# A change to a kernel

A Trainium2 kernel in raw Bass. Each change is traced through the code before it is run; then its result is given, and at the end why.

## The inputs

From the reference program:

~~~python
D_MODEL = 1024
BATCH = 1
SEQ = 256
DEPTH = 1
N_MEM = 256
EPS = 1e-5
NEG = -1e30
BIG = 1e30
N_HEADS_A = 8
N_KV_A = 2
HG_A = N_HEADS_A // N_KV_A
DH_A = 64
CMP_BLOCK = 32
CMP_STRIDE = 16
SUB_PER_CMP = CMP_BLOCK // CMP_STRIDE
SLC_BLOCK = 64
SUB_PER_SLC = SLC_BLOCK // CMP_STRIDE
N_SEL = 16
WINDOW = 512
PHI_HIDDEN = 128
Q_BLOCK = 64
N_HEADS_B = 4
DH_B = 128
CONV_K = 4
CHUNK = 64
NSA_Q = N_HEADS_A * DH_A
NSA_KV = N_KV_A * DH_A
NSA_GATES = 3 * N_HEADS_A
M_INNER = N_HEADS_B * DH_B
IN_COLS = NSA_Q + 6 * NSA_KV + NSA_GATES + 2 * M_INNER + 2 * N_HEADS_B + 2 * D_MODEL
N_HEADS_X = 4
DH_X = D_MODEL // N_HEADS_X
N_EXPERTS = 32
TOP_K = 4
D_FF = D_MODEL
SWIGLU_LIMIT = 7.0
SWIGLU_ALPHA = 1.702
MOE_BLOCK = 256
kernel_name = 'hybrid_nsa_mlstm_moe_block'
~~~

The reference program's inputs, by name, type and shape:

~~~text
x: float32 [1, 256, 1024]
mem: float32 [1, 256, 1024]
g_mix: float32 [1, 1024]
w_in: float32 [1, 1024, 4384]
pe_cmp_k: float32 [1, 32, 64]
pe_cmp_v: float32 [1, 32, 64]
w_phi1_k: float32 [1, 2048, 128]
w_phi2_k: float32 [1, 128, 64]
w_phi1_v: float32 [1, 2048, 128]
w_phi2_v: float32 [1, 128, 64]
w_conv: float32 [1, 4, 512]
b_conv: float32 [1, 512]
w_q_m: float32 [1, 4, 128, 128]
w_k_m: float32 [1, 4, 128, 128]
w_v_m: float32 [1, 4, 128, 128]
b_i: float32 [1, 4]
b_f: float32 [1, 4]
mh_gain: float32 [1, 512]
skip_m: float32 [1, 512]
w_up_a: float32 [1, 512, 1024]
w_up_b: float32 [1, 512, 1024]
w_o_mix: float32 [1, 1024, 1024]
g_x: float32 [1, 1024]
g_mem: float32 [1, 1024]
w_q_x: float32 [1, 1024, 1024]
w_k_x: float32 [1, 1024, 1024]
w_v_x: float32 [1, 1024, 1024]
w_o_x: float32 [1, 1024, 1024]
g_ffn: float32 [1, 1024]
w_router: float32 [1, 1024, 32]
b_router: float32 [1, 32]
w_gu: float32 [1, 32, 1024, 2048]
b_gu: float32 [1, 32, 2048]
w_down: float32 [1, 32, 1024, 1024]
b_down: float32 [1, 32, 1024]
g_final: float32 [1024]
~~~

## The kernel

This version passes the check below. Parts that the changes do not touch are left out, as marked.

~~~python
from contextlib import ExitStack
import concourse.bass as bass
from concourse import mybir
F32 = mybir.dt.float32
I32 = mybir.dt.int32
ALU = mybir.AluOpType
ACT = mybir.ActivationFunctionType
AX = mybir.AxisListType
P = 128
T = 256
TT = T // P
D = 1024
C = D // P
EPS = 1e-5
NEG = -1e30
HA, DA = 8, 64
PAIRS = HA // 2
CMP_BLOCK, CMP_STRIDE = 32, 16
NCMP = T // CMP_STRIDE - 1
CW = 16
HM, DM = 4, 128
HX = 4
NE, TOPK = 32, 4
SLOTS = 64
MORE = T // SLOTS - 1
NBLK = NE + T * TOPK // SLOTS - 1
BCOL = 48
# ... lines 28 to 34 left out
GW = XM0 - KW0
GCOL = GW + 2 * HM
R_MIX, R_X, R_MEM, R_FFN, R_BC, R_WC, R_GAIN, R_SKIP, R_PEK, R_PEV = 0, 8, 16, 24, 32, 36, 52, 56, 64, 96
SLOT_N = 6
# ... lines 39 to 45 stand in the diff
DMAS = {"kwg": 2, "phik": 2, "phiv": 2}
EXPERT_PIECES = ["gu0", "gu1", "gu2", "gu3", "dn0", "dn1"]
HEADS = 3
FILL = [("ga", n) for n in range(4)] + [("gb", n) for n in range(4)] + \
       [("kx", n) for n in range(4)] + [("vx", n) for n in range(4)]
# ... lines 51 to 57 stand in the diff
            g += [f"ta{h - 1}", f"tb{h - 1}"]
# ... lines 59 to 78 left out
    g += [f"ox{HX - 1}"]
# ... lines 80 to 86 stand in the diff
        at[name] = (b, uses[b])
        uses[b] += 1
    return at
AT = placed_groups()
YB = 0
GBK, UBK, XBK, ZBK = 4, 5, 6, 7
def program(nc, A, out):
    ctx = ExitStack()
    with ctx:
        def sb(name, shape, dt=F32):
            return ctx.enter_context(nc.sbuf_tensor(name, shape, dt))
        def sem(name):
            return ctx.enter_context(nc.semaphore(name))
# ... lines 100 to 122 stand in the diff
        mv = sb("mv", [P, TT, HM, DM + 4])
        vrow = sb("vrow", [P, P])
        vT = sb("vT", [P, P])
        w2 = sb("w2", [P, 2, DA])
        ident = sb("ident", [P, P])
# ... lines 128 to 133 left out
        def small(n):
            small_at[0] += n
            assert small_at[0] <= 512
            return sm[:, small_at[0] - n:small_at[0]]
        ss, msq, std, rstd = small(8), small(8), small(8), small(8)
# ... lines 139 to 154 left out
        cst2 = small(16)
        lnm = small(8)
# ... lines 157 to 169 stand in the diff
        wm = r_kx[:, 0:3 * HM * DM].rearrange("p (k h e) -> p k h e", k=3, h=HM)
        sga = r_ga[:].rearrange("p (c t) -> p c t", c=C)
# ... lines 172 to 180 left out
        gmix = kcvc[0:C, 0, 0:P]
        so = r_so[:].rearrange("p (t d) -> p t d", t=TT)
        xm = r_xm.rearrange("p (h t) -> p h t", h=HM)
# ... lines 184 to 187 left out
        blocks = r_dm[:, 0:2 * CMP_BLOCK * NCMP].rearrange("p (k s j) -> p k s j", k=2, s=CMP_BLOCK)
# ... lines 189 to 194 stand in the diff
        junk = {"mix": r_hT, "mem": r_memT, "x": r_xs, "ffn": r_xs}
        lg = r_gb[:, 0:64].rearrange("p (t e) -> p t e", t=TT)
        lgm = r_gb[:, 64:128].rearrange("p (t e) -> p t e", t=TT)
        top = r_gb[:, 128:144].rearrange("p (t e) -> p t e", t=TT)
        mask = r_gb[:, 144:208].rearrange("p (t e) -> p t e", t=TT)
        gexp = r_gb[:, 208:272].rearrange("p (t e) -> p t e", t=TT)
        gate = r_gb[:, 272:336].rearrange("p (t e) -> p t e", t=TT)
        gsum = r_gb[:, 336:340]
# ... lines 203 to 205 left out
        cnt = r_gb[0:NE, 864:865]
# ... lines 207 to 209 left out
        rank = r_gb[0:NE, 928:928 + MORE]
# ... lines 211 to 218 left out
        lge = r_gb[:, 1608:1672].rearrange("p (t e) -> p t e", t=TT)
        pos_b = r_q[:, 0:TT * BCOL].rearrange("p (t b) -> p t b", t=TT)
        gate_b = r_q[:, TT * BCOL:2 * TT * BCOL].rearrange("p (t b) -> p t b", t=TT)
        iota_s = r_q[:, 256:256 + 2 * SLOTS]
        cur = r_q[:, 400:400 + SLOTS]
# ... lines 224 to 235 stand in the diff
        scat = r_dm[:, 512:768]
        loaded = [sem(f"loaded{i}") for i in range(SLOT_N)]
        freed = [sem(f"freed{i}") for i in range(SLOT_N)]
# ... lines 239 to 245 stand in the diff
        odd_freed = [sem(f"odd_freed{j}") for j in range(HEADS)]
        consts, p_chain = sem("consts"), sem("p_chain")
        v_chain, a_chain = sem("v_chain"), sem("a_chain")
        sq_done, msq_ready = sem("sq_done"), sem("msq_ready")
        std_ready, xs_ready = sem("std_ready"), sem("xs_ready")
        gate_e, blk_ready, gelu_in = sem("gate_e"), sem("blk_ready"), sem("gelu_in")
        gelu_e, gelu_done = sem("gelu_e"), sem("gelu_done")
        fabs_ready, softp_ready = sem("fabs_ready"), sem("softp_ready")
        rows_ready, em_done = sem("rows_ready"), sem("em_done")
        conv_ready, silu_e, xc_ready = sem("conv_ready"), sem("silu_e"), sem("xc_ready")
        cm_in, cm_e, cm_done = sem("cm_in"), sem("cm_e"), sem("cm_done")
        s_max, s_exp = sem("s_max"), sem("s_exp")
        s_fac, s_prob = sem("s_fac"), sem("s_prob")
# ... lines 259 to 265 stand in the diff
        g_limited, sig_done, h_ready = sem("g_limited"), sem("sig_done"), sem("h_ready")
        cur_ready, ht_done, hT_ready, g_chain = sem("cur_ready"), sem("ht_done"), sem("hT_ready"), sem("g_chain")
        pt_done, scat_ready = sem("pt_done"), sem("scat_ready")
        yslot_ready, scattered = sem("yslot_ready"), sem("scattered")
        fin_sq, fin_v, fin_std = sem("fin_sq"), sem("fin_v"), sem("fin_std")
        out_ready, out_sem = sem("out_ready"), sem("out_sem")
# ... lines 272 to 278 left out
        def bank(name):
            return ps[:, AT[name][0], :]
        def drained_of(eng, name):
            b, turn = AT[name]
            eng.wait_ge(drained[b], turn + 1)
        def filled_of(eng, name):
            b, turn = AT[name]
            eng.wait_ge(filled[b], turn + 1)
        def is_block(i, n):
            return isinstance(i, int) and i == n
        def wslot(name, rows_, width):
            return ring[:, slot_of[name], 0:rows_ * width].rearrange("p (c n) -> p c n", c=rows_)
# ... lines 291 to 306 stand in the diff
                if n >= SLOT_N:
                    filled_of(sp, LAST_USE[PIECES[n - SLOT_N]])
# ... lines 309 to 331 left out
                else:
                    src = {"kx": "w_k_x", "vx": "w_v_x", "om": "w_o_mix", "qx": "w_q_x", "ox": "w_o_x"}[name[:2]]
                    a = 512 * int(name[2])
                    pairs = [(w8, cols(A[src], a, a + 512))]
# ... lines 336 to 341 stand in the diff
            sp.wait_ge(vrow_clear, 1)
            for name, r, n in (("g_x", R_X, C), ("g_mem", R_MEM, C), ("g_ffn", R_FFN, C),
                               ("b_conv", R_BC, HM), ("mh_gain", R_GAIN, HM), ("skip_m", R_SKIP, HM)):
                sp.dma_start(vrow[r:r + n, :], A[name][0].rearrange("(c p) -> c p", p=P)).then_inc(vec_loaded, 16)
            sp.dma_start(vrow[R_WC:R_WC + 4 * HM, :], A["w_conv"][0].rearrange("r (c p) -> (r c) p", p=P))\
                .then_inc(vec_loaded, 16)
            for r, name in ((R_PEK, "pe_cmp_k"), (R_PEV, "pe_cmp_v")):
                for g in range(2):
                    sp.dma_start(vrow[r:r + CMP_BLOCK, g * DA:(g + 1) * DA], A[name][0]).then_inc(vec_loaded, 16)
# ... lines 351 to 362 left out
            def expert_piece(e, j):
                name = EXPERT_PIECES[j]
                s = eslot[name]
                if j < 4:
                    dst, src = ring[:, s].rearrange("p (k n) -> p k n", k=2), gu_dram[e, j]
                else:
                    dst, src = ring[:, s].rearrange("p (k n) -> p k n", k=4), dn_dram[e, j - 4]
                sp.dma_start(dst, src).then_inc(loaded[s], 16)
            def first_block(part):
                for j in part:
# ... lines 373 to 384 stand in the diff
                    expert_piece(p * 2, j)
            def others(i):
                for j in range(HEADS, 6):
                    sp.wait_ge(freed[eslot[EXPERT_PIECES[j]]], i)
# ... lines 389 to 395 left out
            filled_of(sp, "ox3")
# ... lines 397 to 403 stand in the diff
            even_heads(1)
# ... lines 405 to 431 left out
        def _(pool):
            count = [0]
            def link(ins):
                count[0] += 1
                ins.then_inc(p_chain, 1)
                pool.wait_ge(p_chain, count[0])
# ... lines 438 to 446 left out
            link(pool.affine_select(out=ident[:], in_=ident[:], compare_op=ALU.not_equal, fill=1.0, base=0,
                                    pattern=[[-1, P]], channel_multiplier=1))
            pool.affine_select(out=causal[:, P:T], in_=causal[:, P:T], compare_op=ALU.is_ge, fill=NEG, base=0,
# ... lines 450 to 455 stand in the diff
                last = pool.affine_select(out=mmaskc[:, t], in_=ones[:, 0:CW], compare_op=ALU.is_ge, fill=0.0,
                                          base=P * t - (CMP_BLOCK - 1), pattern=[[-CMP_STRIDE, CW]],
                                          channel_multiplier=1)
            last.then_inc(consts, 1)
            filled_of(pool, "pv3")
            pool.dma_start(x_tok, A["x"][0].rearrange("(t p) d -> p t d", p=P)).then_inc(x_again, 16)
            filled_of(pool, "om1_1")
            for q in range(4):
# ... lines 464 to 469 stand in the diff
            pool.iota(idx16, pattern=[[1, 16]], base=0, channel_multiplier=0, allow_small_or_imprecise_dtypes=True)
            pool.iota(eidx, pattern=[[0, 2]], base=0, channel_multiplier=1, allow_small_or_imprecise_dtypes=True)
# ... lines 472 to 474 left out
            for q in range(4):
                link(pool.affine_select(out=blksel4[:, 0:NE], in_=blksel4[:, 0:NE], compare_op=ALU.not_equal, fill=1.0,
                                        base=-q * NE, pattern=[[-1, NE]], channel_multiplier=1))
# ... lines 478 to 483 left out
        def _(act):
            count = [0]
            def link(ins):
                count[0] += 1
                ins.then_inc(a_chain, 1)
                act.wait_ge(a_chain, count[0])
            def squares(n, name, src, prefix=None):
                for t in range(TT):
                    if prefix:
                        drained_of(act, f"{prefix}0_{t}")
                        drained_of(act, f"{prefix}1_{t}")
                    nc.scalar.activation(junk[name][:, t * D:(t + 1) * D], src[:, t], ACT.Square,
                                         accum_out=ss[:, 2 * n + t:2 * n + t + 1]).then_inc(sq_done, 1)
                act.wait_ge(msq_ready, n + 1)
                nc.scalar.activation(std[:, 2 * n:2 * n + 2], msq[:, 2 * n:2 * n + 2], ACT.Sqrt).then_inc(std_ready, 1)
            def gained(name, dst, g0, n):
                filled_of(act, name)
                b, _ = AT[name]
                for j in range(2):
                    last = nc.scalar.activation(dst[:, 2 * n + j], bank(name)[:, j * T:(j + 1) * T], ACT.Copy,
                                                scale=vT[:, g0 + 2 * n + j:g0 + 2 * n + j + 1])
                last.then_inc(drained[b], 1)
            def copy(name, dst, src, func=ACT.Copy, **kw):
                filled_of(act, name)
# ... lines 508 to 517 stand in the diff
            act.wait_ge(mem_loaded, 32)
            squares(1, "mem", mem_tok)
# ... lines 520 to 523 left out
            for half in range(2):
                for g in range(2):
                    nc.scalar.activation(kskw[half * DA:(half + 1) * DA, 1, g], bank("kwvw")[g * DA:(g + 1) * DA, 0:T],
# ... lines 527 to 536 stand in the diff
            act.wait_ge(conv_ready, 1)
            nc.scalar.activation(r_xc, r_tmp, ACT.Tanh, scale=0.5).then_inc(silu_e, 1)
            drained_of(act, "vec")
# ... lines 540 to 543 left out
            nc.scalar.activation(hid2, hid2, ACT.Tanh, scale=0.7978845608028654).then_inc(gelu_e, 1)
# ... lines 545 to 662 left out
        def _(pe):
            mm = nc.tensor.matmul
            def begin(name):
                b, turn = AT[name]
                if turn:
                    pe.wait_ge(drained[b], turn)
                return ps[:, b, :]
            def end(name, ins):
                ins.then_inc(filled[AT[name][0]], 1)
            def weights(name):
                pe.wait_ge(loaded[slot_of[name]], need[name])
# ... lines 674 to 680 left out
            def feature_group(name, ws, src, kk=C, ready=None):
                o = begin(name)
                for j, w in enumerate(ws):
                    for k in range(kk):
                        if ready and j == 0:
                            ready(k)
                        last = mm(o[:, j * T:(j + 1) * T], w(k), src[:, k, :], start=(k == 0), stop=(k == kk - 1))
                return last
            def token_part(o, w, n, src, t, ready=None):
                for k in range(C):
                    if ready:
                        ready(k)
                    last = mm(o, src[:, k, t * P:(t + 1) * P], w[:, k, 0:n], start=(k == 0), stop=(k == C - 1))
                return last
            def stationary(w, j):
                return lambda k: w[:, k, j * P:(j + 1) * P]
            def chunks_of(prefix):
                return lambda k: drained_of(pe, f"{prefix}{k // 2}")
            pe.wait_ge(consts, 1)
            pe.wait_ge(gmix_loaded, 16)
            end("gmix", nc.tensor.transpose(begin("gmix")[:, 0:C], gmix, ident[0:C, 0:C]))
# ... lines 702 to 710 left out
            end("vec", nc.tensor.transpose(begin("vec")[:, 0:P], vrow[:], ident[:]))
# ... lines 712 to 719 left out
            w = wslot("kwg", C, GCOL)
            feature_group("kwvw", [stationary(w, 0)], hT)
# ... lines 722 to 741 stand in the diff
            oo = [begin("cmpA"), begin("cmpB")]
            wk, wv = wslot("phik", CMP_BLOCK, P), wslot("phiv", CMP_BLOCK, P)
# ... lines 744 to 980 left out
                cross_values(h - 1)
# ... lines 982 to 990 stand in the diff
                    b = YB + 2 * t + n
# ... lines 992 to 998 stand in the diff
            mm(o[:, NE:2 * NE], strict[:, P:T], mask[:, 0], start=True, stop=False)
            end("slot", mm(o[:, NE:2 * NE], strict[:, 0:P], mask[:, 1], start=False, stop=True))
# ... lines 1001 to 1013 stand in the diff
# ... lines 1014 to 1019 left out
            def halves(bk, stationary_, moving, start, stop):
                for n in range(2):
                    last = mm(ps[n * SLOTS:(n + 1) * SLOTS, bk, :], stationary_, moving(n), start=start, stop=stop,
                              skip_group_check=True)
                return last
            def slots_by_expert():
                o = begin("pos")
                mm(o[0:NE, 0:T], mask[:, 0], strict, start=True, stop=False)
                mm(o[0:NE, P:T], mask[:, 1], strict[:, 0:P], start=False, stop=True)
                for t in range(TT):
# ... lines 1030 to 1035 stand in the diff
                for t in range(TT):
                    last = mm(o[0:NE, T:T + 1], mask[:, t], ones[:, 0:1], start=(t == 0), stop=(t == 1))
# ... lines 1038 to 1055 left out
            def down_biases():
                drained_of(pe, "cnt")
                for t in range(TT):
                    for n in range(2):
                        mm(ps[:, YB + 2 * t + n, :], gateT[:, t * P:(t + 1) * P], bdn_rows[:, n * 512:(n + 1) * 512],
# ... lines 1061 to 1068 stand in the diff
                return lambda k, a: w[:, k, a:a + 512]
            def biases():
                for b in range(2):
                    for n in range(2):
                        q = 2 * b + n
                        mm(ps[n * SLOTS:(n + 1) * SLOTS, GBK + b, :], cur[q * NE:(q + 1) * NE, :],
# ... lines 1075 to 1080 stand in the diff
                        for b in range(2):
                            last = halves(GBK + b, xs_(kk), lambda n: w(k, b * D + n * 512), False, kk == 7)
                    last.then_inc(odd_freed[j] if odd and j < HEADS else freed[eslot[EXPERT_PIECES[j]]], 1)
                    after(j)
            def turn_places():
                for t in range(TT):
                    last = nc.tensor.transpose(ps[:, GBK, t * P:(t + 1) * P], placeg[:, t], ident[:])
# ... lines 1088 to 1094 stand in the diff
                    w = piece_rows(4 + j, i, odd)
# ... lines 1096 to 1099 left out
            def tables(j):
# ... lines 1101 to 1107 left out
                else:
                    down_biases()
# ... lines 1110 to 1116 stand in the diff
                        tables if with_tables else lambda j: None)
# ... lines 1118 to 1159 left out
            drained_of(pe, "rt")
            drained_of(pe, "slot")
# ... lines 1162 to 1168 stand in the diff
            with pe.Fori(1, 6) as n:
# ... lines 1170 to 1180 left out
        def _(dve):
            count = [0]
            V = nc.vector
            def link(ins):
                count[0] += 1
                ins.then_inc(v_chain, 1)
                dve.wait_ge(v_chain, count[0])
# ... lines 1188 to 1194 stand in the diff
                link(V.reciprocal(rstd[:, 2 * n:2 * n + 2], std[:, 2 * n:2 * n + 2]))
                for t in range(TT if dst is not None else 0):
                    V.tensor_scalar(dst[:, t], src[:, t], rstd[:, 2 * n + t:2 * n + t + 1], None, ALU.mult)\
                        .then_inc(xs_ready, 1)
            def gained(name, dst, g0, n):
                filled_of(dve, name)
                g = vT[:, g0 + 2 * n:g0 + 2 * n + 2].unsqueeze(2).broadcast_to([P, 2, T])
                drain(name, V.tensor_tensor(dst[:, 2 * n:2 * n + 2],
                                            bank(name).rearrange("p (c t) -> p c t", c=2), g, ALU.mult))
# ... lines 1204 to 1212 stand in the diff
            dve.wait_ge(mem_loaded, 32)
            norm(1, mem_tok, mem_tok)
            filled_of(dve, "vec")
            drain("vec", V.tensor_copy(vT[:, C:P], bank("vec")[:, C:P]))
            drained_of(dve, "vec")
# ... lines 1218 to 1220 left out
                    V.tensor_copy(kskw[half * DA:(half + 1) * DA, 0, g], bank("ksvs")[g * DA:(g + 1) * DA, 0:T])
            drain("ksvs", V.tensor_copy(vsvw[:, 0], bank("ksvs")[:, T:2 * T].rearrange("p (t e) -> p t e", t=TT)))
# ... lines 1223 to 1233 left out
            drain("gn", V.tensor_copy(gflat, bank("gn")[:, 0:2 * 24]))
# ... lines 1235 to 1243 left out
            drain("xm1", V.tensor_copy(xm[:, 2:4], bank("xm1").rearrange("p (c t) -> p c t", c=2)))
# ... lines 1245 to 1467 left out
            for h in range(1, HX):
                if h >= 2:
                    filled_of(dve, f"ox{h - 2}")
# ... lines 1471 to 1476 stand in the diff
                last = V.scalar_tensor_tensor(out=lg[:, t], in0=bank("rt")[:, t * NE:(t + 1) * NE],
                                              scalar=rstd[:, 6 + t:7 + t], in1=brow, op0=ALU.mult, op1=ALU.add)
            drain("rt", last)
            drained_of(dve, "rt")
# ... lines 1481 to 1483 left out
            V.tensor_scalar(negtop.unsqueeze(2), top[:, :, 0:1], -1.0, None, ALU.mult).then_inc(r_top, 1)
# ... lines 1485 to 1493 left out
            for t in range(TT):
# ... lines 1495 to 1509 stand in the diff
                                        scalar=1024.0, in1=mask, op0=ALU.add, op1=ALU.mult))
            drain("slot", V.tensor_scalar(own, own, -1024.0, None, ALU.add))
            drained_of(dve, "slot")
            def pick_expert(i):
                V.tensor_copy(cur, blksel4[:, bass.ds(i, 1)].broadcast_to([P, SLOTS])).then_inc(cur_ready, 1)
# ... lines 1515 to 1531 left out
                link(V.tensor_copy(mT, bank("pos")[0:NE, T:2 * T]))
                link(V.scalar_tensor_tensor(out=posT, in0=bank("pos")[0:NE, 0:T], scalar=1024.0, in1=mT, op0=ALU.add,
                                            op1=ALU.mult))
                drain("pos", V.tensor_scalar(posT, posT, -1024.0, None, ALU.add))
                filled_of(dve, "cnt")
                V.tensor_copy(gateT, bank("cnt")[0:NE, 0:T])
                drain("cnt", V.tensor_copy(cnt, bank("cnt")[0:NE, T:T + 1]))
# ... lines 1539 to 1546 left out
                drain("rank", V.tensor_copy(rank, bank("rank")[0:NE, 0:MORE]))
# ... lines 1548 to 1561 left out
                link(V.tensor_copy(metas[:, 1:17], bank("meta")[0:1, 0:16]))
                link(V.tensor_reduce(metas[:, 0:1], bank("meta")[0:1, 16:16 + MORE], AX.X, ALU.add))
                link(V.tensor_scalar(metas[:, 0:1], metas[:, 0:1], float(NE), None, ALU.add))
                drain("meta", V.tensor_copy(cnt_i[:, 0:17], metas[:, 0:17]))
                filled_of(dve, "blk")
                V.tensor_copy(pos_b[:, :, more], bank("blk")[:, 0:32].rearrange("p (t b) -> p t b", t=TT))
                drain("blk", V.tensor_copy(gate_b[:, :, more], bank("blk")[:, 32:64].rearrange("p (t b) -> p t b", t=TT)))
# ... lines 1569 to 1609 left out
            def four_blocks(n, tables_in=None):
                for e in range(4):
# ... lines 1612 to 1617 stand in the diff
            with dve.Fori(1, 6) as n:
# ... lines 1619 to 1655 left out
~~~

## The check

Each version is built for the chip and then run in the instruction-level simulator with its race detector on. The run must end, and the outputs must be finite and agree with the reference within bounds. A version can fail by a data race, a semaphore race, a deadlock, NaN or inf, wrong values, a read of memory that it has not written, or a refusal by the build. The simulator fills memory that was never written with NaN and refuses most reads of bytes that still belong to an earlier tile.

## Change 1, to the kernel above

~~~diff
--- before.py
+++ after.py
@@ -39,7 +39,7 @@
 SLOT_W = 4096
 PIECES = ["q", "kcvs", "kwg", "xm", "phik", "phiv", "op", "ga0", "ga1", "gb0", "gb1",
           "kx0", "kx1", "vx0", "vx1", "ua", "ub", "om0", "om1", "qx0", "qx1", "ox0", "ox1"]
-LAST_USE = {"q": "q1", "kcvs": "ksvs", "kwg": "if", "xm": "xm1", "phik": "cmpB", "phiv": "cmpB", "op": "op1",
+LAST_USE = {"q": "q1", "kcvs": "ksvs", "kwg": "nw", "xm": "xm1", "phik": "cmpB", "phiv": "cmpB", "op": "op1",
             "ga0": "ga1", "ga1": "ga3", "gb0": "gb1", "gb1": "gb3", "kx0": "kx1", "kx1": "kx3", "vx0": "vx1",
             "vx1": "vx3", "ua": "ub3", "ub": "ub3", "om0": "om0_1", "om1": "om1_1", "qx0": "qx1", "qx1": "qx3",
             "ox0": "ro0_1", "ox1": "ro1_1"}
@@ -51,7 +51,7 @@
 def filler_names(step):
     return [f"{k}{n}" for k, n in FILL[2 * step:2 * step + 2]]
 def group_order():
-    g = ["gmix", "tm0", "tm1", "tm2", "tm3", "q0", "q1", "vec", "kcvc", "ksvs", "kwvw", "gn", "if", "xm0", "xm1",
+    g = ["gmix", "tm0", "tm1", "tm2", "tm3", "q0", "q1", "vec", "kcvc", "ksvs", "kwvw", "nw", "xm0", "gn", "if", "xm1",
          "cmpA", "cmpB", "te0", "te1", "te2", "te3", "op0", "cmpT", "op1", "cmp2", "csA", "csB", "mt"]
     for h in range(HA + 1):
         if h >= 1:
@@ -80,7 +80,7 @@
     g += ["ro0_0", "ro0_1", "ro1_0", "tf0", "tf1", "ro1_1", "tf2", "tf3"]
     return g
 BANKS = 8
-ROUTING = [("rt", 4), ("slot", 5), ("pos", 7), ("cnt", 6), ("rank", 7), ("meta", 6), ("blk", 7)]
+ROUTING = [("rw", 4), ("rt", 5), ("slot", 4), ("pos", 7), ("cnt", 6), ("rank", 7), ("meta", 6), ("blk", 7)]
 def placed_groups():
     at, uses = {}, [0] * BANKS
     for name, b in [(name, i % BANKS) for i, name in enumerate(group_order())] + ROUTING:
@@ -100,23 +100,21 @@
         ps = ctx.enter_context(nc.psum_tensor("ps", [P, BANKS, 512], F32))
         ring = sb("ring", [P, SLOT_N, SLOT_W])
         r_x = sb("r_x", [P, TT * D])
-        r_mem = sb("r_mem", [P, TT * D])
-        r_xs = sb("r_xs", [P, TT * D])
-        r_hT = sb("r_hT", [P, C * T])
+        r_odd = [sb(f"r_odd{j}", [P, SLOT_W]) for j in range(HEADS)]
+        r_at, r_mem = r_odd[0][:, 0:TT * D], r_odd[0][:, TT * D:SLOT_W]
+        r_tp, r_hT = r_odd[1][:, 0:2 * HM * T], r_odd[1][:, 2 * HM * T:SLOT_W]
+        r_xmc, r_xs = r_odd[2][:, 0:2 * HM * T], r_odd[2][:, 2 * HM * T:SLOT_W]
         r_memT = sb("r_memT", [P, C * T])
         r_kx = sb("r_kx", [P, C * T])
         r_ga = sb("r_ga", [P, C * T])
         r_gb = sb("r_gb", [P, C * T])
         r_q = sb("r_q", [P, PAIRS * T])
         r_so = sb("r_so", [P, TT * 512])
-        r_xmc = sb("r_xmc", [P, 2 * HM * T])
         r_xm = r_xmc[:, 0:HM * T]
         r_xc = r_xmc[:, HM * T:2 * HM * T]
-        r_tp = sb("r_tp", [P, 2 * HM * T])
         r_tmp = r_tp[:, 0:HM * T]
         r_p = r_tp[:, HM * T:2 * HM * T]
         r_dm = sb("r_dm", [P, 2 * 2 * T])
-        r_at = sb("r_at", [P, 8 * T])
         kskw = r_at[:, 0:4 * T].rearrange("p (b g t) -> p b g t", b=2, g=2)
         vsvw = r_at[:, 4 * T:6 * T].rearrange("p (b t e) -> p b t e", b=2, t=TT)
         kcvc = r_at[:, 6 * T:8 * T].rearrange("p (b t) -> p b t", b=2)
@@ -157,13 +155,15 @@
         warm = small(1)
         nmaxx, rsumx, rinvx, rs16 = small(8), small(8), small(8), small(2)
         iota_p = small(2)
+        stack4 = small(32)
+        gain2 = small(C)
         x_tok = r_x[:].rearrange("p (t d) -> p t d", t=TT)
         pT = r_x[:].rearrange("p (b k n) -> p b k n", b=2, k=2)
-        mem_tok = r_mem[:].rearrange("p (t d) -> p t d", t=TT)
+        mem_tok = r_mem.rearrange("p (t d) -> p t d", t=TT)
         vx = mem_tok
-        xs = r_xs[:].rearrange("p (t d) -> p t d", t=TT)
-        mqk = r_xs[:].rearrange("p (h k t) -> p h k t", h=HM, k=2)
-        hT = r_hT[:].rearrange("p (c t) -> p c t", c=C)
+        xs = r_xs.rearrange("p (t d) -> p t d", t=TT)
+        mqk = r_xs.rearrange("p (h k t) -> p h k t", h=HM, k=2)
+        hT = r_hT.rearrange("p (c t) -> p c t", c=C)
         memT = r_memT[:].rearrange("p (c t) -> p c t", c=C)
         oxT = memT
         kx = r_kx[:].rearrange("p (c t) -> p c t", c=C)
@@ -189,6 +189,8 @@
         dm = r_dm[:].rearrange("p (b s t) -> p b s t", b=2, s=2)
         px = [r_p.rearrange("p (t m) -> p t m", t=4), r_tmp.rearrange("p (t m) -> p t m", t=4)]
         wr = r_q[:, 512:512 + C * NE].rearrange("p (c e) -> p c e", c=C)
+        nar4 = r_p[:, 512:768]
+        rw4 = r_gb[:, 1680:1936]
         hid_rows, hidT, hid2 = r_p[:, 0:P], r_p[:, P:2 * P], r_p[:, 2 * P:3 * P]
         gelT = r_p[:, 3 * P:4 * P].rearrange("p (g k j) -> p g k j", g=2, k=2)
         pxT = r_dm[:].rearrange("p (b m t) -> p b m t", b=2, m=2)
@@ -224,12 +226,14 @@
         bgu_rows = r_ga[:, 0:512]
         bdn_rows = r_so[0:NE, :]
         gfin = r_xmc[:, 0:D]
-        odd_slot = [[r_at[:], r_mem[:]], [r_tp[:], r_hT[:]], [r_xmc[:], r_xs[:]]]
-        gain_ffn = vT[:, R_FFN:R_FFN + C].unsqueeze(2).broadcast_to([P, C, SLOTS])
-        gain_half = [vT[:, R_FFN + 4 * q:R_FFN + 4 * q + 4].unsqueeze(2).broadcast_to([P, 4, 2 * SLOTS]) for q in range(2)]
+        odd_slot = [r.rearrange("p (k n) -> p k n", k=2) for r in r_odd]
+        x_rows = r_x[:].rearrange("p (t j q k) -> p t j k q", t=TT, j=4, k=2)
+        gain_ffn = gain2.unsqueeze(2).broadcast_to([P, C, SLOTS])
+        gain_half = [gain2[:, 4 * q:4 * q + 4].unsqueeze(2).broadcast_to([P, 4, 2 * SLOTS]) for q in range(2)]
         xg = r_memT[:].rearrange("p (b c s) -> p b c s", b=2, c=C)
         gact, uact, sig, hact = (r_ga[:, 512:1024], r_ga[:, 1024:1536], r_ga[:, 1536:2048], r_kx[:, 0:512])
         hactT = r_kx[:, 512:1024].rearrange("p (c n s) -> p c n s", c=4, n=2)
+        hact_rows = hact.rearrange("p (q k) -> p k q", k=4)
         y_slot = r_kx[:, 1024:1536]
         place = r_dm[:, 0:256].rearrange("p (t s) -> p t s", t=TT)
         placeg = r_dm[:, 256:512].rearrange("p (t s) -> p t s", t=TT)
@@ -239,7 +243,8 @@
         filled = [sem(f"filled{i}") for i in range(BANKS)]
         drained = [sem(f"drained{i}") for i in range(BANKS)]
         vrow_clear, vec_loaded, gmix_loaded = sem("vrow_clear"), sem("vec_loaded"), sem("gmix_loaded")
-        x_loaded, mem_loaded = sem("x_loaded"), sem("mem_loaded")
+        x_loaded, mem_loaded = [sem(f"x_loaded{t}") for t in range(TT)], sem("mem_loaded")
+        first_sq, first_scaled = sem("first_sq"), sem("first_scaled")
         small_loaded, wm_loaded, x_again, wr_loaded = sem("small_loaded"), sem("wm_loaded"), sem("x_again"), sem("wr_loaded")
         late_loaded, gfin_loaded = sem("late_loaded"), sem("gfin_loaded")
         odd_loaded = [sem(f"odd_loaded{j}") for j in range(HEADS)]
@@ -259,7 +264,7 @@
         dm_e, var_ready, lstd_ready = sem("dm_e"), sem("var_ready"), sem("lstd_ready")
         hn_ready, merged_ready = sem("hn_ready"), sem("merged_ready")
         cx_max, cx_inv, cx_prob = sem("cx_max"), sem("cx_inv"), sem("cx_prob")
-        r_top, r_exp, r_gate = sem("r_top"), sem("r_exp"), sem("r_gate")
+        r_top, r_exp, r_gate, r_mask = sem("r_top"), sem("r_exp"), sem("r_gate"), sem("r_mask")
         r_ovf, r_sel = sem("r_ovf"), sem("r_sel")
         place_ready, placeg_ready = sem("place_ready"), sem("placeg_ready")
         gathered, xg_ready = sem("gathered"), sem("xg_ready")
@@ -291,16 +296,14 @@
         w_in = A["w_in"][0].rearrange("(c p) n -> p c n", p=P)
         def cols(w, a, b):
             return w[0].rearrange("(c p) n -> p c n", p=P)[:, :, a:b]
-        gu_dram = A["w_gu"].rearrange("l e (j k p) n -> (l e) j p k n", k=2, p=P)
-        dn_dram = A["w_down"].rearrange("l e (j k p) n -> (l e) j p k n", k=4, p=P)
+        gu_dram = A["w_gu"].rearrange("l e (j p k) n -> (l e) j p k n", k=2, p=P)
+        dn_dram = A["w_down"].rearrange("l e (j p k) n -> (l e) j p k n", k=4, p=P)
         more = slice(NE, NE + 16)
         block = ctx.enter_context(nc.Block())
         @block.sync
         def _(sp):
-            sp.dma_start(gmix, A["g_mix"][0].rearrange("(c p) -> c p", p=P)).then_inc(gmix_loaded, 16)
             x_dram = A["x"][0].rearrange("(t p) d -> p t d", p=P)
-            for t in range(TT):
-                sp.dma_start(x_tok[:, t], x_dram[:, t]).then_inc(x_loaded, 16)
+            sp.dma_start(x_tok[:, 0], x_dram[:, 0]).then_inc(x_loaded[0], 16)
             def piece(name):
                 s = slot_of[name]
                 n = PIECES.index(name)
@@ -336,6 +339,7 @@
                 for dst, src in pairs:
                     sp.dma_start(dst, src).then_inc(loaded[s], 16)
             piece("q")
+            sp.dma_start(gmix, A["g_mix"][0].rearrange("(c p) -> c p", p=P)).then_inc(gmix_loaded, 16)
             m_dram = A["mem"][0].rearrange("(t p) d -> p t d", p=P)
             for t in range(TT):
                 sp.dma_start(mem_tok[:, t], m_dram[:, t]).then_inc(mem_loaded, 16)
@@ -373,12 +377,11 @@
                     filled_of(sp, LAST_USE[PIECES[len(PIECES) + j - SLOT_N]])
                     expert_piece(0, j)
             def odd_half(e, j, k):
-                sp.dma_start(odd_slot[j][k], gu_dram[e, j][:, k]).then_inc(odd_loaded[j], 16)
+                sp.dma_start(odd_slot[j][:, k], gu_dram[e, j][:, k]).then_inc(odd_loaded[j], 16)
             def odd_heads(p):
                 for j in range(HEADS):
                     sp.wait_ge(odd_freed[j], p)
-                    for k in range(2):
-                        odd_half(p * 2 + 1, j, k)
+                    sp.dma_start(odd_slot[j], gu_dram[p * 2 + 1, j]).then_inc(odd_loaded[j], 16)
             def even_heads(p):
                 for j in range(HEADS):
                     sp.wait_ge(freed[eslot[EXPERT_PIECES[j]]], p)
@@ -397,7 +400,7 @@
             odd_half(1, 0, 1)
             odd_half(1, 1, 0)
             first_block(range(4, 6))
-            sp.wait_ge(sq_done, 8)
+            sp.wait_ge(sq_done, 7)
             odd_half(1, 2, 1)
             filled_of(sp, "rt")
             odd_half(1, 1, 1)
@@ -450,6 +453,9 @@
                                pattern=[[-1, P]], channel_multiplier=1)
             pool.affine_select(out=upper[:], in_=ones[:, 0:P], compare_op=ALU.is_ge, fill=0.0, base=0,
                                pattern=[[1, P]], channel_multiplier=-1)
+            for q in range(4):
+                link(pool.affine_select(out=stack4, in_=stack4, compare_op=ALU.not_equal, fill=1.0, base=-32 * q,
+                                        pattern=[[-1, 32]], channel_multiplier=1))
             for t in range(TT):
                 pool.affine_select(out=rmaskc[:, t], in_=rmaskc[:, t], compare_op=ALU.is_ge, fill=NEG,
                                    base=P * t - (CMP_BLOCK - 1), pattern=[[-CMP_STRIDE, CW]], channel_multiplier=1)
@@ -464,6 +470,8 @@
                 pool.dma_start(bgu_rows[q * NE:(q + 1) * NE, :], A["b_gu"][0][:, q * 512:(q + 1) * 512])\
                     .then_inc(late_loaded, 16)
             pool.dma_start(bdn_rows, A["b_down"][0]).then_inc(late_loaded, 16)
+            pool.dma_start(gain2.rearrange("p (j k) -> p j k", k=2), A["g_ffn"][0].rearrange("(j p k) -> p j k", p=P, k=2))\
+                .then_inc(late_loaded, 16)
             filled_of(pool, "sx3")
             filled_of(pool, "pt1")
             pool.dma_start(wr, A["w_router"][0].rearrange("(c p) e -> p c e", p=P)).then_inc(wr_loaded, 16)
@@ -508,10 +516,15 @@
                 nc.scalar.activation(dst, src, func, **kw).then_inc(drained[AT[name][0]], 1)
             def square_root_table():
                 nc.scalar.activation(warm, warm, ACT.Sqrt)
+            act.dma_start(x_tok[:, 1], A["x"][0].rearrange("(t p) d -> p t d", p=P)[:, 1]).then_inc(x_loaded[1], 16)
             act.wait_ge(consts, 1)
             square_root_table()
-            act.wait_ge(x_loaded, 32)
-            squares(0, "mix", x_tok)
+            act.wait_ge(x_loaded[0], 16)
+            nc.scalar.activation(junk["mix"][:, 0:D], x_tok[:, 0], ACT.Square, accum_out=ss[:, 0:1]).then_inc(sq_done, 1)
+            act.wait_ge(msq_ready, 1)
+            nc.scalar.activation(std[:, 0:2], msq[:, 0:2], ACT.Sqrt).then_inc(std_ready, 1)
+            act.wait_ge(first_scaled, 1)
+            nc.scalar.activation(xs[:, 0], x_tok[:, 0], ACT.Copy, scale=rstd[:, 0:1]).then_inc(xs_ready, 1)
             drained_of(act, "gmix")
             gained("tm0", hT, R_MIX, 0)
             gained("tm2", hT, R_MIX, 2)
@@ -527,10 +540,11 @@
                                          ACT.Copy)
             nc.scalar.activation(vsvw[:, 1], bank("kwvw")[:, T:2 * T].rearrange("p (t e) -> p t e", t=TT), ACT.Copy)\
                 .then_inc(drained[AT["kwvw"][0]], 1)
+            copy("nw", nar4, bank("nw")[:, 0:T])
+            copy("xm0", xm[:, 0:2], bank("xm0").rearrange("p (c t) -> p c t", c=2))
             drained_of(act, "gn")
             nc.scalar.activation(gates[:].rearrange("p t h b -> p (t h b)"),
                                  gates[:].rearrange("p t h b -> p (t h b)"), ACT.Tanh, scale=0.5).then_inc(gate_e, 1)
-            copy("xm0", xm[:, 0:2], bank("xm0").rearrange("p (c t) -> p c t", c=2))
             act.wait_ge(fabs_ready, 1)
             link(nc.scalar.activation(rows[:, 3], rows[:, 2], ACT.Exp, scale=-1.0))
             nc.scalar.activation(rows[:, 3], rows[:, 3], ACT.Ln, bias=1.0).then_inc(softp_ready, 1)
@@ -722,20 +736,30 @@
             for t in range(TT):
                 last = token_part(bank("kwvw")[:, T + t * P:T + t * P + P], w[:, :, P:2 * P], P, hT, t)
             end("kwvw", last)
+            def narrow(name, cols_, src, ready=None):
+                o = begin(name)
+                for k in range(C):
+                    if ready:
+                        ready(k)
+                    j = 32 * (k % 4)
+                    last = mm(o[j:j + 32, 0:T], cols_(k), src[:, k, :], start=(k < 4), stop=(k >= 4),
+                              skip_group_check=True)
+                end(name, last)
+            narrow("nw", lambda k: w[:, k, 2 * P:2 * P + 32], hT)
+            weights("xm")
+            w = wslot("xm", C, 512)
+            end("xm0", feature_group("xm0", [stationary(w, 0), stationary(w, 1)], hT))
+            drained_of(pe, "nw")
             o = begin("gn")
             for t in range(TT):
-                last = token_part(o[:, t * 24:(t + 1) * 24], w[:, :, 2 * P:2 * P + 24], 24, hT, t)
+                last = mm(o[:, t * 24:(t + 1) * 24], nar4[:, t * P:(t + 1) * P], stack4[:, 0:24], start=True, stop=True)
             end("gn", last)
             o = begin("if")
-            for k in range(C):
-                for j in range(2):
-                    last = mm(o[32 * j:32 * j + HM, j * T:(j + 1) * T], w[:, k, GW + HM * j:GW + HM * j + HM], hT[:, k, :],
-                              start=(k == 0), stop=(k == C - 1))
+            for j in range(2):
+                last = mm(o[32 * j:32 * j + HM, j * T:(j + 1) * T], stack4[:, 24 + HM * j:24 + HM * j + HM], nar4,
+                          start=True, stop=True)
             end("if", last)
-            weights("xm")
-            w = wslot("xm", C, 512)
-            for n in range(2):
-                end(f"xm{n}", feature_group(f"xm{n}", [stationary(w, 2 * n), stationary(w, 2 * n + 1)], hT))
+            end("xm1", feature_group("xm1", [stationary(w, 2), stationary(w, 3)], hT))
             weights("phik")
             weights("phiv")
             pe.wait_ge(blk_ready, 2)
@@ -982,9 +1006,11 @@
             cross_values(HX - 1)
             project_and_turn("ro", "ox", oxT, "tf", chunks_of("ox"))
             pe.wait_ge(wr_loaded, 16)
+            narrow("rw", lambda k: wr[:, k, :], hT, chunks_of("tf"))
+            drained_of(pe, "rw")
             o = begin("rt")
             for t in range(TT):
-                last = token_part(o[:, t * NE:(t + 1) * NE], wr, NE, hT, t, chunks_of("tf"))
+                last = mm(o[:, t * NE:(t + 1) * NE], rw4[:, t * P:(t + 1) * P], stack4, start=True, stop=True)
             end("rt", last)
             for t in range(TT):
                 for n in range(2):
@@ -992,7 +1018,7 @@
                     drained_of(pe, [name for name in AT if AT[name][0] == b][-1])
                     mm(ps[:, b, :], ident[:], x_tok[:, t, n * 512:(n + 1) * 512], start=True, stop=False,
                        skip_group_check=True)
-            pe.wait_ge(r_gate, 1)
+            pe.wait_ge(r_mask, 1)
             pe.wait_ge(consts, 2)
             o = begin("slot")
             mm(o[:, 0:NE], strict[:, 0:P], mask[:, 0], start=True, stop=True)
@@ -1001,13 +1027,13 @@
             def gather_half(buf, q):
                 for c in range(4):
                     for t in range(TT):
-                        last = mm(ps[:, buf, c * P:(c + 1) * P], x_tok[:, t, (4 * q + c) * P:(4 * q + c + 1) * P],
+                        last = mm(ps[:, buf, c * P:(c + 1) * P], x_rows[:, t, 2 * q + c // 2, c % 2],
                                   place[:, t], start=(t == 0), stop=(t == 1))
                 last.then_inc(gathered, 1)
             def gather_late():
                 for c in range(C):
                     for t in range(TT):
-                        last = mm(ps[:, XBK, c * SLOTS:(c + 1) * SLOTS], x_tok[:, t, c * P:(c + 1) * P],
+                        last = mm(ps[:, XBK, c * SLOTS:(c + 1) * SLOTS], x_rows[:, t, c // 2, c % 2],
                                   place[:, t, 0:SLOTS], start=(t == 0), stop=(t == 1))
                 last.then_inc(gathered, 1)
             def scatter():
@@ -1030,6 +1056,7 @@
                     last = mm(o[0:NE, T + t * P:T + t * P + P], mask[:, t], ident[:], start=True, stop=True)
                 end("pos", last)
             def gates_and_counts():
+                pe.wait_ge(r_gate, 1)
                 o = begin("cnt")
                 for t in range(TT):
                     mm(o[0:NE, t * P:(t + 1) * P], gate[:, t], ident[:], start=True, stop=True)
@@ -1061,8 +1088,8 @@
                            start=False, stop=False, skip_group_check=True)
             def piece_rows(j, uses, odd):
                 if odd and j < HEADS:
-                    pe.wait_ge(odd_loaded[j], uses * 32 + 32)
-                    return lambda k, a: odd_slot[j][k][:, a:a + 512]
+                    pe.wait_ge(odd_loaded[j], uses * 16 + 32)
+                    return lambda k, a: odd_slot[j][:, k, a:a + 512]
                 s = eslot[EXPERT_PIECES[j]]
                 pe.wait_ge(loaded[s], uses * 16 + (16 * dmas[s] + 16))
                 w = ring[:, s].rearrange("p (k n) -> p k n", k=2 if j < 4 else 4)
@@ -1075,6 +1102,8 @@
                            bgu_rows[q * NE:(q + 1) * NE, :], start=True, stop=False, skip_group_check=True)
             def gate_up(xs_, i, heads_used, odd, after):
                 for j in range(4):
+                    if is_block(i, 0) and j % 2 == 0:
+                        pe.wait_ge(xg_ready, 1 + j // 2)
                     w = piece_rows(j, heads_used if j < HEADS else i, odd)
                     for k in range(2):
                         kk = 2 * j + k
@@ -1088,7 +1117,7 @@
                 last.then_inc(pt_done, 1)
             def turn_hidden():
                 for c in range(4):
-                    last = nc.tensor.transpose(ps[:, ZBK, c * P:(c + 1) * P], hact[:, c * P:(c + 1) * P], ident[:])
+                    last = nc.tensor.transpose(ps[:, ZBK, c * P:(c + 1) * P], hact_rows[:, c], ident[:])
                 last.then_inc(ht_done, 1)
             def down(i, odd):
                 for j in range(2):
@@ -1110,7 +1139,8 @@
                     drained_of(pe, "blk")
                     drained_of(pe, "meta")
             def expert_block(i, pair, buf, odd, with_tables=False):
-                pe.wait_ge(xg_ready, pair * 2 + 2)
+                if not is_block(i, 0):
+                    pe.wait_ge(xg_ready, pair * 2 + 2)
                 if with_tables:
                     pe.wait_ge(yslot_ready, i)
                 gate_up(lambda kk: xg[:, buf, kk, odd * SLOTS:(odd + 1) * SLOTS], i, pair, odd,
@@ -1162,7 +1192,7 @@
             pe.wait_ge(place_ready, 1)
             gather_half(XBK, 0)
             gather_half(ZBK, 1)
-            pe.wait_ge(late_loaded, 16 * 5)
+            pe.wait_ge(late_loaded, 16 * 6)
             pe.wait_ge(cur_ready, 1)
             biases()
             four_blocks(0)
@@ -1188,7 +1218,7 @@
             def drain(name, ins):
                 ins.then_inc(drained[AT[name][0]], 1)
             def norm(n, src, dst):
-                dve.wait_ge(sq_done, 2 * n + 2)
+                dve.wait_ge(sq_done, 2 * n + 1)
                 V.tensor_scalar(msq[:, 2 * n:2 * n + 2], ss[:, 2 * n:2 * n + 2], 1.0 / D, EPS, ALU.mult, ALU.add)\
                     .then_inc(msq_ready, 1)
                 dve.wait_ge(std_ready, n + 1)
@@ -1204,9 +1234,18 @@
             def col(r):
                 return vT[:, r:r + 1]
             dve.wait_ge(consts, 1)
+            dve.wait_ge(x_loaded[1], 16)
+            V.scalar_tensor_tensor(out=junk["mix"][:, D:2 * D], in0=x_tok[:, 1], scalar=1.0, in1=x_tok[:, 1],
+                                   op0=ALU.mult, op1=ALU.mult, accum_out=ss[:, 1:2]).then_inc(first_sq, 1)
             filled_of(dve, "gmix")
             drain("gmix", V.tensor_copy(vT[:, 0:C], bank("gmix")[:, 0:C]))
-            norm(0, x_tok, xs)
+            dve.wait_ge(sq_done, 1)
+            dve.wait_ge(first_sq, 1)
+            V.tensor_scalar(msq[:, 0:2], ss[:, 0:2], 1.0 / D, EPS, ALU.mult, ALU.add).then_inc(msq_ready, 1)
+            dve.wait_ge(std_ready, 1)
+            V.reciprocal(rstd[:, 0:2], std[:, 0:2]).then_inc(first_scaled, 1)
+            dve.wait_ge(first_scaled, 1)
+            V.tensor_scalar(xs[:, 1], x_tok[:, 1], rstd[:, 1:2], None, ALU.mult).then_inc(xs_ready, 1)
             drained_of(dve, "gmix")
             gained("tm1", hT, R_MIX, 1)
             gained("tm3", hT, R_MIX, 3)
@@ -1471,6 +1510,8 @@
                 cross_turned(h)
             residual_and_turned("ro", 1.0, "tf", R_FFN)
             norm(3, None, None)
+            filled_of(dve, "rw")
+            drain("rw", V.tensor_copy(rw4, bank("rw")[:, 0:T]))
             dve.wait_ge(consts, 2)
             filled_of(dve, "rt")
             for t in range(TT):
@@ -1495,15 +1536,8 @@
                 last = V.scalar_tensor_tensor(out=lge[:, t], in0=lgm[:, t], scalar=gsum[:, t:t + 1], in1=lge[:, t],
                                               op0=ALU.is_le, op1=ALU.mult)
             link(last)
-            link(V.tensor_tensor(mask, gate, lge, ALU.add))
-            dve.wait_ge(r_exp, 1)
-            link(V.tensor_tensor(gexp, gexp, mask, ALU.mult))
-            link(V.tensor_reduce(gsum[:, 0:2], gexp, AX.X, ALU.add))
-            link(V.reciprocal(gsum[:, 2:4], gsum[:, 0:2]))
-            V.tensor_tensor(gate, gexp, gsum[:, 2:4].unsqueeze(2).broadcast_to([P, TT, NE]), ALU.mult)\
-                .then_inc(r_gate, 1)
-            dve.wait_ge(r_gate, 1)
-            V.tensor_copy(gate_b[:, :, 0:NE], gate)
+            V.tensor_tensor(mask, gate, lge, ALU.add).then_inc(r_mask, 1)
+            dve.wait_ge(r_mask, 1)
             filled_of(dve, "slot")
             own = pos_b[:, :, 0:NE]
             link(V.scalar_tensor_tensor(out=own, in0=bank("slot")[:, 0:2 * NE].rearrange("p (t e) -> p t e", t=TT),
@@ -1612,6 +1646,15 @@
                     block_steps(n * 4 + e, e // 2, e % 2, e == tables_in)
             find_slots(0, 2)
             pick_expert(0)
+            dve.wait_ge(r_exp, 1)
+            link(V.tensor_tensor(gexp, gexp, mask, ALU.mult))
+            link(V.tensor_reduce(gsum[:, 0:2], gexp, AX.X, ALU.add))
+            link(V.reciprocal(gsum[:, 2:4], gsum[:, 0:2]))
+            V.tensor_tensor(gate, gexp, gsum[:, 2:4].unsqueeze(2).broadcast_to([P, TT, NE]), ALU.mult)\
+                .then_inc(r_gate, 1)
+            dve.wait_ge(r_gate, 1)
+            link(V.tensor_copy(gate_b[:, :, 0:NE], gate))
+            dve.wait_ge(late_loaded, 16 * 6)
             take_half(0, XBK, 0, 0)
             take_half(1, ZBK, 0, 1)
             four_blocks(0)
~~~

### Trace

1. Hunks in order.
 - `LAST_USE["kwg"]` becomes "nw"; `group_order` gains "nw" and moves "gn", "if" behind "xm0"; `ROUTING` gains "rw" (bank 4), with "rt" on 5 and "slot" on 4.
 - Six work buffers become halves of `r_odd[0..2]`.
 - New views and smalls: `stack4`, `gain2`, `nar4`, `rw4`, `x_rows`, `hact_rows`.
 - New semaphores: `x_loaded[t]`, `first_sq`, `first_scaled`, `r_mask`.
 - Weight DRAM views become `(j p k)`; `odd_heads` issues one DMA per head; `sq_done` is 7; `late_loaded` is 6 DMAs.
 - ACT and DVE split the first norm; PE gets `narrow`; block 0 waits for `xg_ready` in two parts; the gate computation moves behind `pick_expert(0)`.

2. Banks. By index mod 8: gmix 0, tm0-3 1-4, q0 5, q1 6, vec 7, kcvc 0, ksvs 1, kwvw 2, nw 3, xm0 4, gn 5, if 6, xm1 7, cmpA 0. `begin("nw")` waits for tm2 (ACT `gained`), xm0 for tm3 (DVE), xm1 for vec (DVE). Does ACT deadlock now that it takes xm0 before the gates? PE fills nw, then xm0, then does `drained_of(pe, "nw")`; ACT does `copy("nw")`, `copy("xm0")`, `drained_of(act, "gn")`. Neither waits for something behind its own blocked line. Groups after cmpT keep the same predecessor eight places back, so no new ring arises there.

3. First norm. ACT squares x tile 0 into `ss[:, 0:1]`, DVE squares tile 1 into `ss[:, 1:2]`. DVE waits for `sq_done` 1 and `first_sq` 1 before `msq`; ACT waits for `msq_ready` 1 and writes std; DVE waits for `std_ready` 1, writes rstd with `first_scaled`; both engines wait on that. Junk is r_hT: DVE's half D:2D is later rewritten by ACT's tm2, ordered by ACT's wait on `first_scaled`; ACT's half is rewritten by DVE's tm1 after `sq_done`. Each x half has its own load semaphore, and each reader waits on its own.

4. `sq_done` totals: 1, 3, 5, 7. `norm(n)` waits for 2n+1: 3, 5, 7. SP's wait for 7 is the FFN squares, the last junk writes to r_xs before `odd_half(1, 2, 1)`.

5. `xs_ready` now gets +1 from ACT (tile 0) and +1 from DVE (tile 1). A PE wait for 2 needs both: DVE's mem increments come after `sq_done` 3, raised by ACT instructions behind its scaling, and the Trainium skill's PSUM page states that ScalarE's queue is strict FIFO. A staged wait for 1 before tile 0 would be met by either engine. The PE lines are left out; a tm group holds two chunks across all 256 tokens, so it needs both tiles. This remains a risk, not a finding.

6. `narrow("nw")`: 256 + 24 gate + 8 input/forget columns, so `2*P:2*P+32` covers the slot's tail, assuming GW is 280 as the reference column order gives. k=0..3 go with start=True to partitions 0, 32, 64, 96; k=4..7 accumulate there. Does a later start clear an earlier quadrant's bits? The skill's PSUM page gives the zero region as bank × written quadrants, so each clears only its own. The tensor-engine page allows output start 0/32/64/96 for column tiles.

7. Sum. `stack4[p, i]` is 1 where p - 32q - i = 0. `nar4[:, tokens].T @ stack4[:, 0:24]` adds four partials into [128, 24]; "if" takes columns 24:28 and 28:32. These match the old shapes. PE reads nar4 after `drained_of(pe, "nw")`. nar4 is r_p 512:768; printed r_p neighbours end at 512, and px comes much later.

8. Who clears stack4 before the first `affine_select`, which reads it? No printed memset; lines 438-446 are left out. `warm`, also a `small`, is read by ACT right after consts and needs a clear there, which suggests a clear of the whole `sm`, but the line is unseen. The `small` limit of 512 likewise cannot be totalled; 40 are added. The links complete stack4 before `last.then_inc(consts, 1)`.

9. Router. "rw" waits chunk by chunk for tf, DVE copies to r_gb 1680:1936 (of 2048, past lge's 1672), PE waits, and "rt" sums. hT's last reader is now rw, before rt in PE order, so SP's `filled_of(sp, "rt")` still protects r_hT. "slot" on bank 4 begins after rw's drain. `biases()` into banks 4 and 5 follows drains of rt and slot.

10. Permuted rows. Weight row for (j, k, p) is 256j+2p+k; `x_rows[:, t, 2q+c//2, c%2]` selects d = 256j+2q'+k with kk = 4q+c; `gain2[p, 2j+k]` has the same row. `gather_late` uses c//2, c%2. Down: row 512j+4p+k; `hact_rows[:, c]` takes columns 4q+c. All three agree.

11. Odd heads. Pair 0: two halves, 32. Pair 1: +16, wait 48; pair n: 16n+32. The refill waits for `odd_freed[j]` ≥ p. The contiguous halves map k=0 to r_at and k=1 to r_mem, as before.

12. `late_loaded`: four + bdn + gain2 = 6; PE and DVE both wait for 96, the full total, so no partial count is trusted. DVE's wait precedes the `take_half` that uses gain2.

13. Block 0. j=0 waits for `xg_ready` 1, and j=0 and j=1 read kk 0-3; j=2 waits for 2. Could table groups write bank 7 under `take_half(1, ZBK)`? `four_blocks(0)` on both engines passes no `tables_in`, so no tables run there. turn_hidden into ZBK is behind the wait for 2.

14. Moved gates. Slot needs mask: `r_mask` orders it. `gate` is overwritten only after the mask read finished. `gates_and_counts` waits for `r_gate`. Does `find_slots(0, 2)`, now ahead of the `gate_b` write, read it? Its body is left out; separate `place_ready` and `placeg_ready` suggest that only place is made there. `gate_b` itself is closed by a link.

15. Weighing. Every printed count, bank and index closes. The riskiest new access is PE's read of `nar4` and `rw4` right after the narrow groups, closed by `drained_of(pe, "nw")` and `drained_of(pe, "rw")`. Remaining doubt lies in unseen lines: stack4's clear, the xs wait and find_slots. The forecast is a pass.

Verdict before the run: it passes the check (chance of passing: 75 in 100).

### Result

The version passed the check. It also gave the right result on a Trainium2 chip.

## Why change 1 passed

A near version failed with a data race:

~~~text
RaceCondition: Single-core race (core 0)
READ(r_q) without proper synchronization with prior op WRITE(r_q) which is DVE instruction #299, but this READ is only synchronized with DVE instructions through #298.
Prior Instruction I-4537 : DVE TensorCopy wait:S[r_gate]>=1 out=[dt.float32@r_q_set+96:[[1024, 128], [48, 2], [1, 32]]] in=[dt.float32@r_gb_set+272:[[2048, 128], [1, 64]]] 
[cut]
~~~

From that version to this one (the hunks that bear on the fault; 12 others are left out):

~~~diff
--- before.py
+++ after.py
@@ -1652,5 +1654,6 @@
                 .then_inc(r_gate, 1)
             dve.wait_ge(r_gate, 1)
-            V.tensor_copy(gate_b[:, :, 0:NE], gate)
+            link(V.tensor_copy(gate_b[:, :, 0:NE], gate))
+            dve.wait_ge(late_loaded, 16 * 6)
             take_half(0, XBK, 0, 0)
             take_half(1, ZBK, 0, 1)
~~~

The weakest place is `gate_b`. The change moves its copy from before the slot work to just before `take_half` and the blocks. In the old place, a linked `scalar_tensor_tensor` and `drained_of(dve, "slot")` followed the copy on DVE, so DVE waited for later DVE instructions before any block ran. In the new place those waits lie before the copy.

What holds now is `link(V.tensor_copy(gate_b[:, :, 0:NE], gate))`, which increments `v_chain` and makes DVE wait for that count.

The near version had the bare `V.tensor_copy(gate_b[:, :, 0:NE], gate)`. Its message names that write: I-4537, a DVE TensorCopy waiting on `r_gate`, out at `r_q` offset 96, which is `TT * BCOL`, the start of `gate_b`. The read was synchronized only through DVE #298, likely the `r_gate` multiply, while the copy is #299. The reader is cut off; likely it is a DVE read of `gate_b` in the left-out block code. The added `late_loaded` wait concerns DMAs and orders no DVE write.

The deciding rule fits the message and is stated on the Trainium skill's VectorE page: a same-engine read-after-write on DVE is not made safe by the DRAIN emitted after every DVE op. That page also says one intervening DVE op removes the staleness it measured, so whether the near version would harm a chip is open and not run.

The trace in hindsight. Step 14 decided it in one clause: "`gate_b` itself is closed by a link." It asked only whether `find_slots` reads `gate_b`, not which lines after the copy read it or which waits the move took away, and step 15 ranked `nar4` and `rw4` as riskiest instead.

Step 2 is false in "Groups after cmpT keep the same predecessor eight places back" for the `ROUTING` groups: these have fixed banks, and "slot", formerly on bank 5, now follows "rw" on bank 4, as step 9 has it.

Steps 5, 8 and 14 rested on left-out lines (the PE wait on `xs_ready`, the clear of `stack4`, `find_slots`), and step 6 assumed GW is 280. The pass settles these for the check, and the correct chip result shows no harm there.

To carry over. When a block that ends in an unlinked same-engine write is moved nearer its readers, list the waits that followed it in the old place and find the one that covers the write in the new place.
